# A change to a kernel

A Trainium2 kernel in raw Bass. Each change is traced through the code before it is run; then its result is given, and at the end why.

## The inputs

From the reference program:

~~~python
D_MODEL = 1024
BATCH = 1
SEQ = 256
DEPTH = 2
CTX_LEN = 256
GRID_W = 64
EPS = 1e-6
MLA_HEADS = 4
MLA_Q_RANK = 256
MLA_KV_RANK = 128
MLA_NOPE = 64
MLA_ROPE = 32
MLA_V = 64
ROPE_BASE = 10000.0
Q_BLOCK = 128
NA_HEADS = 4
NA_DIM = 64
NA_KR = 8
NA_KC = 16
ML_HEADS = 4
ML_QK = 64
ML_V = 128
ML_CHUNK = 128
N_EXPERTS = 16
D_EXPERT = 1024
EC_FACTOR = 2
MLA_W = MLA_HEADS * MLA_V
NA_W = NA_HEADS * NA_DIM
ML_W = ML_HEADS * ML_V
IN_SIZES = (MLA_Q_RANK, MLA_KV_RANK, MLA_ROPE,
            NA_W, NA_W, NA_W,
            ML_HEADS * ML_QK, ML_HEADS * ML_QK, ML_W, ML_W, 4 * ML_HEADS,
            3 * D_MODEL)
D_IN = sum(IN_SIZES)
kernel_name = 'hybrid_mla_natten_mlstm_ecmoe_diffusion'
_drawn_inputs = setup_inputs
def setup_inputs(seed: int = 0) -> dict:
    key = jax.random.key(seed)
    ks = iter(jax.random.split(key, 32))
    nrm = lambda shape, scale: jax.random.normal(next(ks), shape, jnp.float32) * scale
    L, D = DEPTH, D_MODEL
    f_bias = jnp.linspace(3.0, 6.0, ML_HEADS)
    gate_base = jnp.concatenate([jnp.zeros(ML_HEADS), f_bias, jnp.zeros(ML_HEADS), f_bias])
    return {
        'x': nrm((BATCH, SEQ, D), 1.0),
        'c': nrm((BATCH, D), 1.0),
        'ctx': nrm((BATCH, CTX_LEN, D), 1.0),
        'c_ctx': nrm((D,), 1.0),
        'w_mod': nrm((L, D, 6 * D), 0.5 * D ** -0.5),
        'b_mod': nrm((L, 6 * D), 0.02),
        'g_pre1': 1.0 + nrm((L, D), 0.02),
        'g_post1': 1.0 + nrm((L, D), 0.02),
        'g_pre2': 1.0 + nrm((L, D), 0.02),
        'g_post2': 1.0 + nrm((L, D), 0.02),
        'w_in': nrm((L, D, D_IN), D ** -0.5),
        'g_q': 1.0 + nrm((L, MLA_Q_RANK), 0.02),
        'g_kv': 1.0 + nrm((L, MLA_KV_RANK), 0.02),
        'w_uq': nrm((L, MLA_Q_RANK, MLA_HEADS, MLA_NOPE + MLA_ROPE), MLA_Q_RANK ** -0.5),
        'w_ukv': nrm((L, MLA_KV_RANK, MLA_HEADS, MLA_NOPE + MLA_V), MLA_KV_RANK ** -0.5),
        'rpb': nrm((L, NA_HEADS, 2 * NA_KR - 1, 2 * NA_KC - 1), 0.1),
        'b_ml_gates': gate_base + nrm((L, 4 * ML_HEADS), 0.1),
        'g_ml': 1.0 + nrm((L, ML_W), 0.02),
        'w_br_mla': nrm((L, MLA_W, D), MLA_W ** -0.5),
        'w_br_na': nrm((L, NA_W, D), NA_W ** -0.5),
        'w_br_ml': nrm((L, ML_W, D), ML_W ** -0.5),
        'w_out': nrm((L, D, D), D ** -0.5),
        'w_router': nrm((L, D, N_EXPERTS), D ** -0.5),
        'w_e1': nrm((L, N_EXPERTS, D, D_EXPERT), D ** -0.5),
        'w_e3': nrm((L, N_EXPERTS, D, D_EXPERT), D ** -0.5),
        'w_e2': nrm((L, N_EXPERTS, D_EXPERT, D), D_EXPERT ** -0.5),
    }
def setup_inputs(seed=0):
    import zlib
    import numpy as np
    out = dict(_drawn_inputs(seed))
    spreads = {}
    factors = {'g_post2': 3.091, 'g_q': 7.716, 'g_kv': 2.715, 'rpb': 5.281}
    for name, (base, spread) in spreads.items():
        noise = np.random.default_rng([zlib.crc32(name.encode()), seed]).standard_normal(out[name].shape)
        drawn = base * np.exp(spread * noise) if base else spread * noise
        out[name] = jnp.asarray(drawn.astype(out[name].dtype))
    for name, factor in factors.items():
        out[name] = (out[name] * factor).astype(out[name].dtype)
    return out
~~~

## The kernel

This version passes the check below. Parts that the changes do not touch are left out, as marked.

~~~python
from contextlib import ExitStack
import numpy as np
import concourse.bass as bass
from concourse import mybir
F32 = mybir.dt.float32
ALU = mybir.AluOpType
ACT = mybir.ActivationFunctionType
AX = mybir.AxisListType
P = 128
D = 1024
KD = D // P
CTX = 256
SEQ = 256
T = CTX + SEQ
# ... lines 15 to 29 left out
SLOT = 2048
BLK = SLOT // KD
# ... lines 32 to 43 left out
class Layer:
    def __init__(self, n):
        self.n = n
        self.streams = [0, 1] if n == 0 else [1]
        self.chunks = [2 * s + c for s in self.streams for c in range(2)]
        self.t0 = self.chunks[0] * P
        self.tq = slice(self.t0, T)
        self.nt = len(self.chunks)
        self.ns = len(self.streams)
        self.units = [(kind, 2 * hp + i, t) for kind in ("mla", "na") for hp in range(HEADS // 2) for t in self.chunks
                      for i in range(2)]
        self.pairs = [(h, d) for h in range(HEADS) for d in range(2)]
        self.M = CAP * self.ns
        self.NT = P // self.M
        self.NW = D // self.NT
UNITS0, PAIRS0 = 32, 8
LAYER0 = dict(
    params_mg=16, params=64, wgp_ready=1, wuqr_ready=1, v_ones=1, rel_loaded=16 * 2 * HEADS, rel_mm=1, rel_turned=1, rel_ready=1,
    n1_rstd=4, n1_xn=4, n1_tr=KD, n1_lat=KD, n1_ctx=KD, n2_rstd=4, router_scaled=1, shift_ready=1, xt_lo=4, xt_hi=4, xt_act=4, xt_dve=4,
    abs_f=1, log1p=1, rows_ready=1, rows_tr=1, cols_ready=1, sc_ready=HEADS, nm_ready=PAIRS0, e1_ready=4 * PAIRS0,
    exp_done=4 * PAIRS0, p_ready=PAIRS0, num_ready=2 * PAIRS0, num_used=2 * PAIRS0, head_rstd=1, hn_ready=1,
# ... lines 65 to 71 stand in the diff
    scattered=32, ya_added=33,
)
def before(name, l):
    return LAYER0[name] * l
SUMMED = {2: 6, 3: 15}
FIRST_SUMMED = [(0, 1), (2,), (3,), (4, 5), (6, 7), (), ()]
def mods_summed(l, u):
    return [(o, u - first) for o, first in SUMMED.items() if l == 0 and first <= u < first + KD]
def weight_loads(layer):
    loads = [("mod", *MOD_GROUPS[5 if layer else 0], k) for k in range(KD)]
    for c, ks in zip((C_MQ, C_MK, C_MV, C_MV + BLK, C_NQ, C_NK, C_NV), FIRST_SUMMED):
        loads.append(("in", layer, c, BLK))
        if layer == 0:
            loads += [("mod", *MOD_GROUPS[1], k) for k in ks]
    loads += [("in", layer, C_CKV, C_NQ - C_CKV)]
    loads += [("in", layer, c, BLK) for c in (C_CQ, C_MO, C_MO + BLK)]
    loads += [("in", layer, C_BG + m * D, BLK) for m in range(3)]
    loads += [("branch", layer, jp) for jp in range(2)]
    for jp in range(KD // 2):
        for m in range(3):
            if jp:
                loads += [("in", layer, C_BG + m * D + jp * BLK, BLK)]
# ... lines 94 to 98 left out
    loads += [("out", layer, nb) for nb in range(D // BLK)]
# ... lines 100 to 121 left out
def pj_index(l, name):
    return l * len(PROJECTIONS) + PROJECTIONS.index(name)
# ... lines 124 to 166 left out
def expert_load(l, e, m, q):
    return BASE[l] + len(ring_loads(l)) + EXPERT_LOADS.index((e, m, q))
def backbone(nc, x, c, ctx, c_ctx, w_mod, b_mod, g_pre1, g_post1, g_pre2, g_post2, w_in, g_q, g_kv, w_uq, w_ukv,
             rpb, b_ml_gates, g_ml, w_br_mla, w_br_na, w_br_ml, w_out, w_router, w_e1, w_e3, w_e2, rope, out):
    with ExitStack() as stack:
# ... lines 172 to 174 left out
        def sem(name):
            if name not in sems:
                sems[name] = stack.enter_context(nc.semaphore(name))
            return sems[name]
        layers = [Layer(0), Layer(1)]
        X = sb("X", 4, D)
# ... lines 181 to 207 left out
        stat = sb("stat", 64)
# ... lines 209 to 238 left out
        xn1 = view(12304, 4, D)
        junk1 = view(19968, D)
# ... lines 241 to 262 left out
        Ym = view(14336, 4, D)
        G1 = view(18432, 2, D)
        tmp1 = view(20480, D)
        junk_y = view(12288, D)
# ... lines 267 to 271 left out
        Yg = view(12288, 2, D)
        Ya = view(14336, 4, D)
        sghs, hids, hidTs = ([view(18432 + 512 * b, 512), view(18432 + 256 * b, 256)] for b in range(3))
        G2s = [view(8192, 2, D), view(7168, 2, D)]
        tmp2s = [view(10240, D), view(9216, D)]
        junk2 = view(18432, D)
# ... lines 278 to 290 left out
        ps = stack.enter_context(nc.psum_tensor("ps", [P, 8, 512], F32))
# ... lines 292 to 295 left out
        spare_slots = {**{f"mix{i}": view(SLOT * i, SLOT) for i in range(4)},
                       "ctx_rows": X[:, 0:2, :].rearrange("p a d -> p (a d)"), "mixer_consts": mixer_consts[:, 0:SLOT],
# ... lines 298 to 309 left out
        def _(sp):
# ... lines 311 to 316 left out
            for s, src in ((1, x), (0, ctx)):
                sp.dma_start(X[:, 2 * s:2 * s + 2, :], src.rearrange("a (c p) d -> p (a c) d", p=P)).then_inc(sem("x_loaded"), 16)
            def spare_free(l, name):
# ... lines 320 to 330 left out
                elif name == "ya0":
                    if l:
                        sp.wait_ge(sem("merged"), before("merged", l) + KD)
                    else:
                        sp.wait_ge(sem("x_post1"), 2)
                elif name in ("ya1", "gains"):
                    sp.wait_ge(sem("x_post1"), before("x_post1", l) + layers[l].nt)
                elif name == "yg":
                    sp.wait_ge(sem("n2_rstd"), before("n2_rstd", l) + layers[l].nt)
                    sp.wait_ge(sem("mod_summed"), 4)
                elif name == "xst1":
                    sp.wait_ge(sem("logit_parts"), before("logit_parts", l) + layers[l].nt)
                else:
                    sp.wait_ge(sem("wo_ready"), before("wo_ready", l) + 4 * layers[l].nt)
# ... lines 345 to 350 left out
            for l in range(2):
                n_ring, n_expert = BASE[l], BASE[l] + len(ring_loads(l))
                for (kind, lw, *a), j in issue_order(l):
# ... lines 354 to 362 left out
                    if kind == "branch":
# ... lines 364 to 368 left out
                        cols = slice(jp * BLK, (jp + 1) * BLK)
                        for k0, w in ((0, w_br_mla), (2, w_br_na), (4, w_br_ml)):
                            k1 = k0 + w.shape[1] // P
                            sp.dma_start(branches[jp % 2][:, k0:k1, :], w[lw, :, cols].rearrange("(k p) n -> p k n", p=P))\
# ... lines 373 to 379 left out
                    elif kind == "out":
                        load(n, w_slot(n).rearrange("p (k n) -> p k n", k=KD),
                             w_out[lw, :, a[0] * BLK:(a[0] + 1) * BLK].rearrange("(k p) n -> p k n", p=P))
# ... lines 383 to 387 left out
            for s in range(2):
                sp.wait_ge(sem("x_post2"), before("x_post2", 1) + s + 1)
                sp.dma_start(out[0, s * P:(s + 1) * P, :], X[:, 2 + s, :]).then_inc(sem("out_stored"), 16)
            sp.wait_ge(sem("out_stored"), 32)
        @block.gpsimd
        def _(pool):
# ... lines 394 to 451 left out
            for j in range(1, 4):
                own(pool.tensor_tensor(sum4[:, :], sum4[:, :], ident[:, 32 * j:32 * j + ROPE], ALU.add))
# ... lines 454 to 546 left out
            for l, L in enumerate(layers):
# ... lines 548 to 555 left out
                for g in range(GROUPS):
# ... lines 557 to 566 left out
                    if g == 0:
                        pool.wait_ge(used, expert_load(l, 3, 0, 3) + 1 if l else expert_load(l, 2, 0, 3) + 1)
                        pool.memset(Ya[:, 4 - L.nt:4, :], 0.0).then_inc(sem("ya_added"), 1)
# ... lines 570 to 575 left out
        def _(pe):
# ... lines 577 to 613 left out
            def mod_turn(o):
# ... lines 615 to 619 left out
                for b in range(4):
                    cols = slice(128 * b, 128 * b + 128) if g == 0 else paired(b)
                    mm = transpose(ps[:, 7, 128 * b:128 * b + 128], src[:, cols], P)
                mm.then_inc(sem("mod_tr"), 1)
            def norm_turn(l, which, src, chunks):
                n = f"n{which}"
                pe.wait_ge(sem(f"{n}_xn"), before(f"{n}_xn", l) + len(chunks))
# ... lines 627 to 675 left out
            for l, L in enumerate(layers):
# ... lines 677 to 794 left out
                if l == 0:
                    pe.wait_ge(sem("num_used"), len(L.pairs) * L.nt // 2)
# ... lines 797 to 811 left out
                pe.wait_ge(sem("num_used"), before("num_used", l) + len(L.pairs) * L.nt // 2)
# ... lines 813 to 917 left out
                for jp in range(KD // 2):
                    wb = branches[jp % 2]
                    pe.wait_ge(sem(f"branch_landed_{jp % 2}"), 48 * (2 * l + jp // 2 + 1))
                    for m in range(3):
                        if jp:
                            wg = blk(next_slot())
                        for half in range(2):
                            if u >= 3:
                                pe.wait_ge(sem("mg_used"), before("mg_used", l) + u - 2)
                            cols = slice(half * P, (half + 1) * P)
# ... lines 928 to 946 left out
                def spread_gate(which):
                    row = gate_row(l, which)
                    for si, s in enumerate(L.streams):
                        for half in range(2):
                            g = si * 2 + half
                            if which == 1 and g >= 2:
                                pe.wait_ge(sem("g1_taken"), before("g1_taken", l) + g - 1)
# ... lines 954 to 959 left out
                for t in L.chunks:
                    for nb in range(D // BLK):
                        if o >= 6:
                            pe.wait_ge(sem("wo_taken"), before("wo_taken", l) + o - 5)
                        for k in range(KD):
                            mm = pe.matmul(ps[:, o % 6, 0:BLK], merged[:, k, t * P:(t + 1) * P], wo[nb][:, k, :],
                                           start=k == 0, stop=k == KD - 1)
                            if k == 0 and t == L.chunks[-1] and nb:
                                mm.then_inc(used, 1)
                        mm.then_inc(sem("wo_ready"), 1)
                        o += 1
                    if t == L.chunks[0]:
# ... lines 972 to 975 left out
                pe.wait_ge(sem("wo_ready"), before("wo_ready", l) + o)
                pe.nop().then_inc(used, 1)
                pe.wait_ge(sem("router_scaled"), l + 1)
                pe.wait_ge(sem("g1_taken"), before("g1_taken", l) + 2 * L.ns)
                for si, s in enumerate(L.streams):
# ... lines 981 to 983 left out
                pe.wait_ge(sem("wo_taken"), before("wo_taken", l) + o)
                def turn_rows(j):
                    t, b = L.chunks[j], 4 * (j % 2)
                    pe.wait_ge(sem("x_post1"), before("x_post1", l) + j + 1)
# ... lines 988 to 990 left out
                    for k in range(KD):
                        mm = transpose(ps[:, b + k // 4, k % 4 * P:(k % 4 + 1) * P], X[:, t, paired(k)], P)
# ... lines 993 to 995 left out
                def logit_parts(j):
                    t = L.chunks[j]
# ... lines 998 to 1004 left out
                def logit_sums(j):
                    t = L.chunks[j]
                    at = (t % 2 * L.ns + L.streams.index(t // 2)) * N_EXP
# ... lines 1008 to 1012 left out
                for j in range(L.nt):
                    turn_rows(j)
                    if L.nt == 4 and j == 0:
                        continue
                    for i in ([0, 1] if L.nt == 4 and j == 1 else [j]):
# ... lines 1018 to 1035 left out
                M, NT, NW = L.M, L.NT, L.NW
                nb, NB_ = NW // P, 4 * L.ns
                def gather(g, pieces):
# ... lines 1039 to 1041 left out
                    for b, si in pieces:
                        s = L.streams[si]
                        if l == 0 and g == 0 and s:
                            pe.wait_ge(sem("mod_row"), 5)
                        for i in range(4):
                            k = 4 * b + i
                            for c2 in range(2):
                                mm = pe.matmul(ps[:, 4 + 2 * s + b, i * P:(i + 1) * P], X[:, 2 * s + c2, paired(k)],
                                               Srs[l][:, si, c2, :], start=c2 == 0, stop=c2 == 1)
                        mm.then_inc(sem("gathered"), 1)
                def turn_gates(g):
                    pe.wait_ge(sem("weighted"), before("weighted", l) + g + 1)
                    if g == GROUPS - 1:
                        pe.wait_ge(sem("g2_taken"), before("g2_taken", l) + 2 * L.ns)
# ... lines 1056 to 1093 left out
                def turn_units(e):
                    pe.wait_ge(sem("hid_ready"), before("hid_ready", l) + e + 1)
                    for b in range(nb):
                        mm = transpose(ps[:, 2, b * P:(b + 1) * P], hids[l][:, paired(b)], P)
                    mm.then_inc(sem("hid_tr"), 1)
                def expert_out(e):
# ... lines 1100 to 1102 left out
                    for q in range(4):
                        w = next_slot().rearrange("p (k n) -> p k n", k=2)
                        for k in range(2):
                            kk = 2 * q + k
                            lhs = hidTs[l][:, (kk % nb) * P + (kk // nb) * M:(kk % nb) * P + (kk // nb) * M + M]
# ... lines 1108 to 1146 left out
        def _(act):
# ... lines 1148 to 1152 left out
            def copy(o, i):
                return act.activation(o, i, ACT.Copy)
            def rstd(o, i, n):
                own(act.activation(o, i, ACT.Ln, bias=eps_t[:, 0:1], scale=1.0 / n))
                return act.activation(o, o, ACT.Exp, scale=-0.5)
            def exp_ln():
                act.preload_act_table_set("natural_log_exp_and_others")
            def mod_cols(o):
# ... lines 1161 to 1163 left out
                copy(modT[:, l, g, :, :, :], src).then_inc(sem("mod_col"), 1)
            def norm_stat(which, t, junk):
                own(act.activation(junk, X[:, t, :], ACT.Square, accum_out=stat[:, t:t + 1]))
                rstd(stat[:, t:t + 1], stat[:, t:t + 1], D).then_inc(sem(f"n{which}_rstd"), 1)
# ... lines 1168 to 1189 left out
            own(copy(vcol[:, 0:30], ps[:, 7, 0:30]))
            for s, at in ((1, 0), (0, 8)):
                ins = copy(cT[:, :, s:s + 1], vcol[:, at:at + 8].rearrange("p (k a) -> p k a", a=1))
            ins.then_inc(sem("vcol_ready"), 1)
            exp_ln()
            for l, L in enumerate(layers):
                tq, nt = L.tq, L.nt
# ... lines 1197 to 1202 left out
                if l == 0:
                    for k in range(KD):
                        act.wait_ge(sem("n1_tr"), k + 1)
                        copy(hT[:, k, 0:CTX], ps[:, k % 2, 0:CTX]).then_inc(sem("raw_ctx"), 1)
# ... lines 1207 to 1233 left out
                copy(gcol, ps[:, 4, 0:256].rearrange("p (t r) -> p t r", t=4))
# ... lines 1235 to 1253 left out
                act.wait_ge(sem("num_used"), before("num_used", l) + len(L.pairs) * nt // 2)
                act.wait_ge(sem("act_own"), done[0])
                for t in L.chunks:
                    for h in range(HEADS):
                        ins = act.activation(E[0][:, t, 0:ML_V], hml[:, t, h, :], ACT.Square,
                                             accum_out=stat[:, 16 + 4 * t + h:17 + 4 * t + h])
                        own(ins)
                a = stat[:, 16 + 4 * L.chunks[0]:32]
                rstd(a, a, ML_V).then_inc(sem("head_rstd"), 1)
                b = bank(l, "ckv")
                copy(ckv, b)
                took(act.activation(sq[:, 2, :], b, ACT.Square))
                took_plain(kr_parts, bank(l, "kr_parts"))
                for c2 in range(2):
                    b = bank(l, f"cq{c2}")
                    copy(cq[:, c2, tq], b[:, tq])
                    took(act.activation(sq[:, c2, tq], b[:, tq], ACT.Square))
                b = bank(l, "kr")
                copy(kT[64:96, :, 0:CTX], b[64:96, 0:CTX].rearrange("p (a t) -> p a t", a=1).to_broadcast([32, HEADS, CTX]))
                copy(kr_a, b[64:96, CTX:T])
                took(copy(kr_b, b[96:128, 0:SEQ]))
                for j, (name, n_) in ((1, ("ckv_sum", P)), (0, ("cq_sum", Q_RANK))):
                    b = bank(l, name)
                    cols = tq if j == 0 else slice(0, T)
                    own(act.activation(rs2[j][:, cols], b[:, cols], ACT.Ln, bias=eps_t[:, 0:1], scale=1.0 / n_))
                    took(act.activation(rs2[j][:, cols], rs2[j][:, cols], ACT.Exp, scale=-0.5))
# ... lines 1280 to 1287 left out
                for hp in range(HEADS // 2):
                    b = bank(l, f"k{hp}")
                    copy(kT[0:64, 2 * hp, :], b[0:64, :])
# ... lines 1291 to 1297 left out
                def pt_copy(i):
# ... lines 1299 to 1302 left out
                    copy(PT[i % 2][:, 0:n_], ps[:, 2 + i % 2, 0:n_]).then_inc(sem("attn_pt"), 1)
                nu = len(L.units)
                for i in range(nu + 1):
                    if i < nu:
# ... lines 1307 to 1310 left out
                        act.activation(Pa[i % 2][:, 0:n_], ps[:, i % 2, 0:n_], ACT.Exp, bias=stat[:, 32 + i % 2:33 + i % 2],
                                       accum_out=stat[:, 34 + i % 2:35 + i % 2]).then_inc(sem("attn_exp"), 1)
# ... lines 1313 to 1325 left out
                    act.activation(sg_m[u % 3][:, tq], src[:, tq], ACT.Sigmoid).then_inc(sem("mg_sig"), 1)
                    if l == 0 and u in (8, 17):
                        mod_cols(1 if u == 8 else 2)
                exp_ln()
                def gate_rows_taken(which, G):
                    for si, s in enumerate(L.streams):
                        for half in range(2):
                            act.wait_ge(sem(f"g{which}_ready"), before(f"g{which}_ready", l) + 2 * si + half + 1)
                            copy(G[:, s, 512 * half:512 * half + 512], ps[:, gate_bank(which, 2 * si + half), :]).then_inc(sem(f"g{which}_taken"), 1)
                def post_stat(which, t, Y, junk):
                    own(act.activation(junk, Y[:, t, :], ACT.Square, accum_out=stat[:, 40 + t:41 + t]))
                    rstd(stat[:, 40 + t:41 + t], stat[:, 40 + t:41 + t], D).then_inc(sem(f"post{which}_rstd"), 1)
                o = 0
                for j, t in enumerate(L.chunks):
                    for nb in range(4):
                        if j and nb == 3:
# ... lines 1342 to 1355 stand in the diff
                        .then_inc(sem("xt_act"), 1)
                def parts_taken(j):
                    cols = slice(L.chunks[j] * P, (L.chunks[j] + 1) * P)
                    act.wait_ge(sem("logit_parts"), before("logit_parts", l) + j + 1)
                    copy(lgT[:, cols], ps[:, 2, cols]).then_inc(sem("lgT_ready"), 1)
                if nt == 4:
                    rows_turned(0)
                    rows_turned(1)
                    parts_taken(0)
                    parts_taken(1)
                    rows_turned(2)
                    parts_taken(2)
                else:
                    rows_turned(0)
                    parts_taken(0)
                tl = L.chunks[-1]
                act.wait_ge(sem("x_post1"), before("x_post1", l) + nt)
                own(act.activation(junk_y, X[:, tl, :], ACT.Square, accum_out=stat[:, tl:tl + 1]))
                rows_turned(nt - 1)
                rstd(stat[:, tl:tl + 1], stat[:, tl:tl + 1], D).then_inc(sem("n2_rstd"), 1)
                parts_taken(nt - 1)
# ... lines 1377 to 1379 left out
                NW = L.NW
                def scale_rows(g):
                    for si, s in enumerate(L.streams):
                        for c2 in range(2):
# ... lines 1384 to 1388 left out
                            act.activation(Srs[l][:, si, c2, :], hots[l][:, si, c2, :], ACT.Identity, scale=stat[:, t:t + 1])\
# ... lines 1390 to 1403 left out
                for e in range(N_EXP + 1):
# ... lines 1405 to 1409 left out
                    if e:
                        act.wait_ge(sem("hid_tr"), before("hid_tr", l) + e)
                        copy(hidTs[l][:, 0:NW], ps[:, 2, 0:NW]).then_inc(sem("hidT_ready"), 1)
# ... lines 1413 to 1419 left out
                    if at == 3:
                        act.wait_ge(sem("gt_tr"), before("gt_tr", l) + g + 1)
                        copy(GT[:, 0:L.ns, :], ps[:, 4, 0:256 * L.ns].rearrange("p (s t) -> p s t", s=L.ns))\
# ... lines 1423 to 1426 left out
                for j, t in enumerate(L.chunks):
                    act.wait_ge(sem("ya_added"), before("ya_added", l) + 4 * L.ns * (GROUPS - 1) + 2 * (j + 1) + 1)
                    post_stat(2, t, Ya, junk2)
        @block.vector
        def _(dve):
# ... lines 1432 to 1436 left out
            def mod_row(o):
# ... lines 1438 to 1444 left out
                own(dve.tensor_tensor(dst, ps[:, 6, :], b_row[:, :], ALU.add))
                dve.scalar_tensor_tensor(out=dst, in0=dst, scalar=one_add[:, g:g + 1], in1=g_row[:, :],
                                         op0=ALU.add, op1=ALU.mult).then_inc(sem("mod_row"), 1)
            def mod_part(o, k):
                n = ring_loads(0).index(("mod", *MOD_GROUPS[o], k))
# ... lines 1450 to 1456 left out
                for s in range(2):
                    if k:
                        ins = dve.scalar_tensor_tensor(out=acc[s], in0=w_slot(n), scalar=cT[:, k, s:s + 1], in1=acc[s],
                                                       op0=ALU.mult, op1=ALU.add)
                    else:
                        ins = dve.tensor_scalar(acc[s], w_slot(n), cT[:, k, s:s + 1], None, ALU.mult)
                ins.then_inc(sem("mod_part"), 1)
            def mod4_part(k):
# ... lines 1465 to 1468 left out
                for j in range(4):
                    cols = slice(512 * j, 512 * j + 512)
                    if k:
                        ins = dve.scalar_tensor_tensor(out=mod4_acc[j], in0=w[:, cols], scalar=cT[:, k, 1:2], in1=mod4_acc[j],
                                                       op0=ALU.mult, op1=ALU.add)
                    else:
                        ins = dve.tensor_scalar(mod4_acc[j], w[:, cols], cT[:, k, 1:2], None, ALU.mult)
                ins.then_inc(sem("mod_part"), 1)
            def norm_rows(l, which, j, t, dst):
                n = f"n{which}"
                dve.wait_ge(sem(f"{n}_rstd"), before(f"{n}_rstd", l) + j + 1)
                a, b = dst[:, t, :], X[:, t, :]
                if which == 2:
                    a, b = a.rearrange("p (q k i) -> p q k i", q=4, k=2), b.rearrange("p (q i k) -> p q k i", q=4, k=2)
                dve.tensor_scalar(a, b, stat[:, t:t + 1], None, ALU.mult).then_inc(sem(f"{n}_xn"), 1)
            def norm_lat(l, which, hdst):
                n = f"n{which}"
                sc, sh = ((SC1, SH1), (SC2, SH2))[which - 1]
                for k in range(KD):
                    dve.wait_ge(sem(f"{n}_tr"), before(f"{n}_tr", l) + k + 1)
                    dve.tensor_scalar(hdst[:, k, CTX:T], ps[:, 2 + k % 2, 0:SEQ], mod_col(l, sc, k, 1), mod_col(l, sh, k, 1),
                                      ALU.mult, ALU.add).then_inc(sem(f"{n}_lat"), 1)
            dve.wait_ge(sem("consts_ready"), 1)
            for l, L in enumerate(layers):
                tq, nt = L.tq, L.nt
                for t in range(4):
                    norm_rows(l, 1, t, t, xn1)
                if l == 0:
# ... lines 1497 to 1502 left out
                    for k in range(KD):
                        v = hT[:, k, CTX:T]
                        dve.tensor_scalar(v, v, mod_col(0, SC1, k, 1), mod_col(0, SH1, k, 1), ALU.mult, ALU.add)\
# ... lines 1506 to 1513 left out
                fg = slice(64, 128)
                dve.scalar_tensor_tensor(out=rA[fg, :], in0=rF[fg, :], scalar=-1.0, in1=rF[fg, :],
                                         op0=ALU.mult, op1=ALU.max).then_inc(sem("abs_f"), 1)
# ... lines 1517 to 1519 left out
                own(dve.tensor_tensor_scan(out=rF[fg, :], data0=ones[fg, 0:1].to_broadcast([64, T]), data1=rS[fg, :],
                                           initial=0.0, op0=ALU.mult, op1=ALU.add))
# ... lines 1522 to 1525 left out
                for d in range(2):
                    rows = slice(32 * d, 32 * d + 32)
# ... lines 1528 to 1533 left out
                    dve.tensor_tensor(natural(R3[:, 1, :]), plain(rF), plain(rM), ALU.add)
                    ins = dve.tensor_scalar(natural(R3[:, 2, :]), plain(rM), -1.0, None, ALU.mult)
# ... lines 1536 to 1540 left out
                def exponents(u):
                    h, d = L.pairs[u]
                    dve.wait_ge(sem("nm_ready"), before("nm_ready", l) + u + 1)
                    if u >= 2:
                        dve.wait_ge(sem("num_ready"), before("num_ready", l) + (u - 1) * (nt // 2))
                    for s in range(4):
# ... lines 1547 to 1549 left out
                        dve.scalar_tensor_tensor(out=E[u % 2][:, s, t0 * P:t1 * P], in0=ps[:, 3 + d, t0 * P:t1 * P],
                                                 scalar=gcol[:, s, r:r + 1], in1=mask[:, m:m + (t1 - t0) * P],
                                                 op0=ALU.add, op1=ALU.min).then_inc(sem("e1_ready"), 1)
                def weigh(u):
                    h, d = L.pairs[u]
                    dve.wait_ge(sem("sc_ready"), before("sc_ready", l) + h + 1)
                    for s in range(4):
# ... lines 1557 to 1561 left out
                        ins = dve.tensor_tensor(e, sc, e, ALU.mult)
                    ins.then_inc(sem("p_ready"), 1)
                def head_out(u):
                    h, d = L.pairs[u]
                    r = 32 * d + h
                    for pi in range(nt // 2):
                        o = u * (nt // 2) + pi
                        ta = L.chunks[2 * pi]
                        b = ps[:, 5 + o % 2, 0:258].rearrange("p (t v) -> p t v", t=2)
                        den = b[:, :, ML_V:ML_V + 1]
                        z = stat[:, 48:50].rearrange("p (t v) -> p t v", v=1)
                        dve.wait_ge(sem("num_ready"), before("num_ready", l) + o + 1)
                        own(dve.scalar_tensor_tensor(out=z, in0=den, scalar=-1.0, in1=enm[:, ta:ta + 2, r:r + 1],
                                                     op0=ALU.mult, op1=ALU.max))
                        own(dve.scalar_tensor_tensor(out=z, in0=den, scalar=1.0, in1=z, op0=ALU.mult, op1=ALU.max))
                        own(dve.reciprocal(z, z))
                        for ti in range(2):
                            hh = hml[:, ta + ti, h, :]
                            if d == 0:
                                ins = dve.tensor_scalar(hh, b[:, ti, 0:ML_V], stat[:, 48 + ti:49 + ti], None, ALU.mult)
                            else:
                                ins = dve.scalar_tensor_tensor(out=hh, in0=b[:, ti, 0:ML_V], scalar=stat[:, 48 + ti:49 + ti],
                                                               in1=hh, op0=ALU.mult, op1=ALU.add)
# ... lines 1585 to 1595 left out
                c0 = L.chunks[0]
                hv = hml[:, c0:4, :, :].rearrange("p t h v -> p (t h) v")
                rb = stat[:, 16 + 4 * c0:32].rearrange("p (a v) -> p a v", v=1).to_broadcast([P, 4 * nt, ML_V])
                dve.wait_ge(sem("head_rstd"), before("head_rstd", l) + 1)
                dve.tensor_tensor(hv, hv, rb, ALU.mult).then_inc(sem("hn_ready"), 1)
# ... lines 1601 to 1605 left out
                own(dve.tensor_tensor(kr_a, kr_a, cos, ALU.mult))
                own(dve.tensor_tensor(kr_b, kr_b, sin, ALU.mult))
                def heads(a):
                    return a.rearrange("p (a t) -> p a t", a=1).to_broadcast([32, HEADS, SEQ])
                dve.tensor_tensor(kT[64:96, :, CTX:T], heads(kr_a), heads(kr_b), ALU.add)
                dve.wait_ge(sem("proj_taken"), pj_index(l, "cq_sum") + 1)
                for c2 in range(2):
                    at = COL_GQ + 2 * l + c2
                    dve.scalar_tensor_tensor(out=cq[:, c2, tq], in0=cq[:, c2, tq], scalar=vcol[:, at:at + 1],
                                             in1=rs2[0][:, tq], op0=ALU.mult, op1=ALU.mult)
                dve.scalar_tensor_tensor(out=ckv, in0=ckv, scalar=vcol[:, COL_GKV + l:COL_GKV + l + 1],
                                         in1=rs2[1], op0=ALU.mult, op1=ALU.mult).then_inc(sem("lowrank_ready"), 1)
# ... lines 1618 to 1620 left out
                for h in range(HEADS):
                    dve.wait_ge(sem("hm_tr"), before("hm_tr", l) + h + 1)
                    at = COL_GML + 4 * l + h
                    dve.tensor_scalar(mT[:, h, tq], ps[:, 4 + h % 2, tq], vcol[:, at:at + 1], None, ALU.mult)\
                        .then_inc(sem("hm_taken"), 1)
                dve.wait_ge(sem("hm_taken"), before("hm_taken", l) + HEADS)
                def gate_head(h):
                    dve.wait_ge(sem("proj_taken"), pj_index(l, f"mo{h}") + 1)
                    dve.tensor_tensor(mT[:, h, tq], mT[:, h, tq], sgo[:, h, tq], ALU.mult).then_inc(sem("mlstm_out"), 1)
# ... lines 1630 to 1633 left out
                own(dve.tensor_tensor(ql, ql, heads(cos), ALU.mult))
                own(dve.tensor_tensor(qrt[64:96, :, :], qrt[64:96, :, :], heads(sin), ALU.mult))
                dve.tensor_tensor(ql, ql, qrt[64:96, :, :], ALU.add).then_inc(sem("roped"), 1)
                gate_head(2)
                gate_head(3)
                def row_max(i):
# ... lines 1640 to 1642 left out
                    if kind == "na" and t >= 2:
# ... lines 1644 to 1646 left out
                        own(dve.tensor_tensor(loc, loc, BT[:, h, d0:d0 + 4, :].rearrange("p d c -> p (d c)"), ALU.add))
                    dve.tensor_reduce(stat[:, 32 + i % 2:33 + i % 2], ps[:, i % 2, 0:n_], AX.X, ALU.max, negate=True)\
                        .then_inc(sem("attn_max"), 1)
                def normalise(i):
                    n_ = T if L.units[i][2] >= 2 else CTX
                    dve.wait_ge(sem("attn_exp"), before("attn_exp", l) + i + 1)
                    own(dve.reciprocal(stat[:, 36 + i % 2:37 + i % 2], stat[:, 34 + i % 2:35 + i % 2]))
                    dve.tensor_scalar(Pa[i % 2][:, 0:n_], Pa[i % 2][:, 0:n_], stat[:, 36 + i % 2:37 + i % 2], None, ALU.mult)\
# ... lines 1655 to 1668 left out
                for u in range(24):
# ... lines 1670 to 1673 left out
                    if m == 0:
                        dve.tensor_tensor(dst, sg_m[u % 3][:, tq], ps[:, 3 + u % 3, tq], ALU.mult).then_inc(sem("mg_used"), 1)
                    else:
                        dve.tensor_tensor(tmp_m[:, tq], sg_m[u % 3][:, tq], ps[:, 3 + u % 3, tq], ALU.mult)\
                            .then_inc(sem("mg_used"), 1)
                        dve.wait_ge(sem("mg_used"), before("mg_used", l) + u + 1)
                        ins = dve.tensor_tensor(dst, dst, tmp_m[:, tq], ALU.add)
                        if m == 2:
                            ins.then_inc(sem("merged"), 1)
                            dve.wait_ge(sem("merged"), before("merged", l) + 2 * jp + half + 1)
                        else:
                            own(ins)
                    if l == 0 and u == 15:
                        mod_row(2)
                    for o, k in mods_summed(l, u):
                        mod_part(o, k)
                if l == 0:
                    mod_row(3)
                def post(which, j, t, Y, G, tmp):
                    s = t // 2
                    if t % 2 == 0:
                        dve.wait_ge(sem(f"g{which}_taken"), before(f"g{which}_taken", l) + 2 * L.streams.index(s) + 2)
                    dve.wait_ge(sem(f"post{which}_rstd"), before(f"post{which}_rstd", l) + j + 1)
                    own(dve.scalar_tensor_tensor(out=tmp, in0=Y[:, t, :], scalar=stat[:, 40 + t:41 + t], in1=G[:, s, :],
# ... lines 1698 to 1703 stand in the diff
                def rows_turned(j):
                    dve.wait_ge(sem("xt_hi"), before("xt_hi", l) + j + 1)
                    dve.tensor_copy(XTs[l][:, L.chunks[j], 4:KD, :], ps[:, 4 * (j % 2) + 1, :].rearrange("p (k t) -> p k t", k=4))\
                        .then_inc(sem("xt_dve"), 1)
                def logits_of(j):
                    t = L.chunks[j]
                    si = L.streams.index(t // 2)
                    a = t % 2 * ns + si
                    dve.wait_ge(sem("logits"), before("logits", l) + j + 1)
                    dve.wait_ge(sem("n2_rstd"), before("n2_rstd", l) + j + 1)
                    dve.scalar_tensor_tensor(out=lg[:, a, :], in0=ps[:, 3 + 4 * (j % 2), a * N_EXP:(a + 1) * N_EXP],
                                             scalar=stat[:, t:t + 1], in1=shl[:, si, :],
                                             op0=ALU.mult, op1=ALU.add).then_inc(sem("logits_used"), 1)
                for j, t in enumerate(L.chunks[:-1]):
# ... lines 1718 to 1727 stand in the diff
                for j in range(nt // 2, nt - 1):
                    rows_turned(j)
                for j in range(nt - 1):
                    logits_of(j)
                rows_turned(nt - 1)
                logits_of(nt - 1)
                dve.wait_ge(sem("logits_used"), before("logits_used", l) + nt)
                def per_token(at):
                    return stat[:, at:at + 2 * ns].rearrange("p (a e) -> p a e", e=1).to_broadcast([P, 2 * ns, N_EXP])
                own(dve.tensor_reduce(stat[:, 52:52 + 2 * ns], lgs, AX.X, ALU.max, negate=True))
                dve.tensor_tensor(lgs, lgs, per_token(52), ALU.add).then_inc(sem("lg_shift"), 1)
                dve.wait_ge(sem("lg_exp"), before("lg_exp", l) + 1)
                own(dve.tensor_reduce(stat[:, 56:56 + 2 * ns], lgs, AX.X, ALU.add))
                own(dve.reciprocal(stat[:, 60:60 + 2 * ns], stat[:, 56:56 + 2 * ns]))
                dve.tensor_tensor(af, lgs, per_token(60), ALU.mult).then_inc(sem("aff_ready"), 1)
                if l == 0:
# ... lines 1744 to 1750 left out
                own(dve.tensor_tensor_scan(out=affT[0:R, :], data0=ones[0:R, 0:1].to_broadcast([R, SEQ]), data1=msk[0:R, :],
                                           initial=0.0, op0=ALU.mult, op1=ALU.add))
                own(dve.tensor_tensor(csum[0:R, :], affT[0:R, :], msk[0:R, :], ALU.mult))
                dve.tensor_scalar(csum[0:R, :], csum[0:R, :], -1.0, None, ALU.add).then_inc(sem("rank_ready"), 1)
# ... lines 1755 to 1770 left out
                NW, NB_ = L.NW, 4 * ns
                def gathered_lat(g):
                    for k in range(KD):
# ... lines 1774 to 1776 left out
                        ins = dve.tensor_scalar(XSTs[l][g % 2][:, k, :, (ns - 1) * CAP:ns * CAP],
                                                ps[:, 6 + b, i * P:(i + 1) * P].rearrange("p (e j) -> p e j", e=GROUP),
                                                mod_col(l, SC2, k, 1), mod_col(l, SH2, k, 1), ALU.mult, ALU.add)
                        if i == 3:
                            ins.then_inc(sem("xs_lat"), 1)
                def scatter_add(g):
                    for o in range(NB_):
                        si, c2, half = o // 4, (o // 2) % 2, o % 2
                        y = Ya[:, 2 * L.streams[si] + c2, half * 512:(half + 1) * 512]
                        dve.wait_ge(sem("scattered"), before("scattered", l) + g * NB_ + (o + 1))
                        dve.tensor_tensor(y, y, ps[:, 4 + o % 4, :], ALU.add).then_inc(sem("ya_added"), 1)
                gathered_lat(0)
                for e in range(N_EXP + 1):
# ... lines 1790 to 1796 left out
                    if e < N_EXP:
                        dve.wait_ge(sem("silu"), before("silu", l) + e + 1)
                        dve.wait_ge(used, expert_load(l, e, 1, 3) + 1)
                        dve.tensor_tensor(hids[l][:, 0:NW], sghs[l][:, 0:NW], ps[:, 1, 0:NW], ALU.mult)\
# ... lines 1801 to 1811 left out
                for j, t in enumerate(L.chunks):
                    post(2, j, t, Ya, G2s[l], tmp2s[l])
                if l == 0:
                    dve.wait_ge(sem("x_post2"), 4)
def mod_loaded(o):
    l = 1 if o == 5 else 0
    return BASE[l] + ring_loads(l).index(("mod", *MOD_GROUPS[o], KD - 1)) + 1
# ... lines 1819 to 1823 left out
def gathered_by(L, g, b, si):
    return before("gathered", L.n) + 2 * L.ns * g + gather_pieces(L, g).index((b, si)) + 1
# ... lines 1826 to 1839 left out
def paired(b):
    return slice(2 * P * (b // 2) + b % 2, 2 * P * (b // 2) + 2 * P, 2)
# ... lines 1842 to 1846 left out
def kernel(**inputs):
# ... lines 1848 to 1860 left out
    args.append(nc.dram_tensor("out_0_dram", (1, SEQ, D), _mybir.dt.from_np(_np.dtype("float32")), kind="ExternalOutput").ap())
# ... lines 1862 to 1864 left out
~~~

## The check

Each version is built for the chip and then run in the instruction-level simulator with its race detector on. The run must end, and the outputs must be finite and agree with the reference within bounds. A version can fail by a data race, a semaphore race, a deadlock, NaN or inf, wrong values, a read of memory that it has not written, or a refusal by the build. The simulator fills memory that was never written with NaN and refuses most reads of bytes that still belong to an earlier tile.

## Change 1, to the kernel above

~~~diff
--- before.py
+++ after.py
@@ -65,7 +65,7 @@
     hm_tr=HEADS, mlstm_out=HEADS, hm_taken=HEADS, lowrank_ready=1, roped=1,
     attn_score=UNITS0, attn_max=UNITS0, attn_exp=UNITS0, attn_p=UNITS0, attn_tr=UNITS0, attn_pt=UNITS0,
     attn_v=UNITS0 // 2, attn_o=UNITS0 // 2, mg_gate=18, mg_sig=24, mg_branch=24, mg_used=24, merged=KD,
-    wo_ready=16, wo_taken=16, g1_ready=4, g1_taken=4, g2_ready=4, g2_taken=4, post1_rstd=4, post2_rstd=4,
+    wo_ready=16, wo_squared=16, wo_taken=16, post1_summed=4, g1_ready=4, g1_taken=4, g2_ready=4, g2_taken=4, post1_rstd=4, post2_rstd=4,
     x_post1=4, x_post2=4, logit_parts=4, lgT_ready=4, logits=4, logits_used=4, lg_shift=1, lg_exp=1, aff_ready=1, affT_tr=1, rank_ready=1, rank_tr=1,
     hot_ready=16, rows_scaled=16, weighted=4, gathered=16, gt_tr=4, gt_ready=4, xs_lat=8, xs_ctx=8, silu=N_EXP,
     hid_ready=N_EXP, hid_tr=N_EXP, hidT_ready=N_EXP, y_taken=N_EXP,
@@ -1342,14 +1342,16 @@
                             act.wait_ge(sem("x_post1"), before("x_post1", l) + j)
                             norm_stat(2, L.chunks[j - 1], junk_y)
                         act.wait_ge(sem("wo_ready"), before("wo_ready", l) + o + 1)
-                        copy(Ym[:, t, nb * BLK:(nb + 1) * BLK], ps[:, o % 6, 0:BLK]).then_inc(sem("wo_taken"), 1)
+                        at = 16 + 4 * t + nb
+                        act.activation(Ym[:, t, nb * BLK:(nb + 1) * BLK], ps[:, o % 6, 0:BLK], ACT.Square, accum_out=stat[:, at:at + 1])\
+                            .then_inc(sem("wo_squared"), 1)
                         o += 1
                     if j == 0:
                         if l == 0:
                             mod_cols(3)
                         gate_rows_taken(1, G1)
-                    act.wait_ge(sem("wo_taken"), before("wo_taken", l) + o)
-                    post_stat(1, t, Ym, junk_y)
+                    act.wait_ge(sem("post1_summed"), before("post1_summed", l) + j + 1)
+                    rstd(stat[:, 40 + t:41 + t], stat[:, 40 + t:41 + t], D).then_inc(sem("post1_rstd"), 1)
                 def rows_turned(j):
                     act.wait_ge(sem("xt_lo"), before("xt_lo", l) + j + 1)
                     copy(XTs[l][:, L.chunks[j], 0:4, :], ps[:, 4 * (j % 2), :].rearrange("p (k t) -> p k t", k=4))\
@@ -1698,6 +1700,23 @@
                                                  op0=ALU.mult, op1=ALU.mult))
                     dve.tensor_tensor(X[:, t, :], X[:, t, :], tmp, ALU.add).then_inc(sem(f"x_post{which}"), 1)
                     dve.wait_ge(sem(f"x_post{which}"), before(f"x_post{which}", l) + j + 1)
+                def post1(j, t):
+                    s = t // 2
+                    if t % 2 == 0:
+                        dve.wait_ge(sem("g1_taken"), before("g1_taken", l) + 2 * L.streams.index(s) + 2)
+                    for nb in range(4):
+                        o = 4 * j + nb
+                        cols = slice(nb * BLK, (nb + 1) * BLK)
+                        dve.wait_ge(sem("wo_squared"), before("wo_squared", l) + o + 1)
+                        if nb == 3:
+                            dve.tensor_reduce(stat[:, 40 + t:41 + t], stat[:, 16 + 4 * t:20 + 4 * t], AX.X, ALU.add)\
+                                .then_inc(sem("post1_summed"), 1)
+                        dve.tensor_tensor(Ym[:, t, cols], ps[:, o % 6, 0:BLK], G1[:, s, cols], ALU.mult).then_inc(sem("wo_taken"), 1)
+                    dve.wait_ge(sem("wo_taken"), before("wo_taken", l) + 4 * (j + 1))
+                    dve.wait_ge(sem("post1_rstd"), before("post1_rstd", l) + j + 1)
+                    dve.scalar_tensor_tensor(out=X[:, t, :], in0=Ym[:, t, :], scalar=stat[:, 40 + t:41 + t], in1=X[:, t, :],
+                                             op0=ALU.mult, op1=ALU.add).then_inc(sem("x_post1"), 1)
+                    dve.wait_ge(sem("x_post1"), before("x_post1", l) + j + 1)
                 ns = L.ns
                 R = N_EXP * ns
                 lgs, af = lg[:, 0:2 * ns, :], aff[:, 0:2 * ns, :]
@@ -1718,10 +1737,10 @@
                     if l == 0:
                         for k in ((0, 1, 2, 3), (4, 5), (6, 7))[j]:
                             mod4_part(k)
-                    post(1, j, t, Ym, G1, tmp1)
+                    post1(j, t)
                 for j in range(nt // 2):
                     rows_turned(j)
-                post(1, nt - 1, L.chunks[-1], Ym, G1, tmp1)
+                post1(nt - 1, L.chunks[-1])
                 dve.wait_ge(sem("shift_ready"), l + 1)
                 own(dve.tensor_reduce(shl[:, 0:ns, :], ps[:, 6, 0:P * ns].rearrange("p (s k e) -> p s e k", s=ns, k=KD),
                                       AX.X, ALU.add))
~~~

### Trace

**Step 1. The diff, hunk by hunk.**
- Hunk 1 (table): adds `wo_squared=16` and `post1_summed=4` to `LAYER0`, the per-layer offsets used by `before`.
- Hunk 2 (ACT): the `copy` of `ps[:, o % 6, 0:BLK]` into `Ym` becomes a `Square` with `accum_out=stat[:, 16+4t+nb]`, and it increments `wo_squared` instead of `wo_taken`. The wait on `wo_taken` and the call `post_stat(1, ...)` go. A wait on `post1_summed` and an `rstd` on `stat[:, 40+t]` that increments `post1_rstd` come in.
- Hunk 3 (DVE): new `post1(j, t)`. It touches `g1_taken`, `wo_squared`, `post1_summed`, `wo_taken`, `post1_rstd`, `x_post1`, PSUM banks 0 to 5, `G1`, `Ym`, `X` and `stat`.
- Hunk 4 (DVE): `post(1, ...)` becomes `post1(...)`, once in the loop over `L.chunks[:-1]` and once for the last chunk, with `rows_turned(j)` for `range(nt // 2)` still between them.

**Step 2. Table counts.** In layer 0, nt = 4, so `wo_squared` gets 4·4 = 16 increments and `post1_summed` gets 4. `wo_taken` gets 16 from DVE and `post1_rstd` gets 4 from ACT. All match `LAYER0`, so the layer 1 thresholds have the right offsets.

**Step 3. The new ACT instruction.** It reads fp32 PSUM and writes SBUF, with an accumulator output into one fp32 column. The Trainium skill, page "ScalarE: Activation LUTs", lists Square as an activation function and allows an accumulator output. Columns run from 16+0 to 16+15 = 31. Did anything still need columns 16 to 31? They held the head statistics, read by DVE at `dve.tensor_tensor(hv, hv, rb, ALU.mult)`. That read feeds `hn_ready`, the head transposes, `mT`, the branch products and `merged`, and only then `wo_ready`. The rewrite comes later, so the bytes are free.

**Step 4. The sum and the rstd.** For j=0, t=0 in layer 0, DVE at nb=3 has waited for `wo_squared` ≥ 4, so columns 16 to 19 are written. It reduces [P,4] to [P,1] in column 40 and increments `post1_summed` to 1. ACT waits for 1, runs Ln through `own`, then Exp, and increments `post1_rstd`. DVE waits for `post1_rstd` ≥ 1 before using column 40 as a scalar. Each transfer has a semaphore behind it.

**Step 5. `Ym` written twice.** ACT writes the squares into `Ym[:, t, cols]`, then DVE writes `ps * G1` over them after `wait_ge(wo_squared, o+1)`. The final `scalar_tensor_tensor` reads `Ym[:, t, :]` after `wo_taken` ≥ 4(j+1), which covers the same-engine read after write. In value, X + rstd · (y·G1) equals the old X + (y·rstd·G1) up to rounding.

**Step 6. PSUM banks.** Does PE overwrite a bank that DVE still reads? PE at o=6 waits for `wo_taken` ≥ 1, which is DVE's read of o=0 in bank 0, and that read itself came after ACT's Square of o=0. At o=15, bank 3, it waits for 10, which covers o=9. ACT and DVE reads of one bank are serialized by `wo_squared`. No collision follows. `ps * G1` has only one PSUM input, which VectorE allows.

**Step 7. The first chunks, run for progress (layer 0).** PE issues o=0..3 without a `wo_taken` wait. ACT squares four blocks, then takes the gate rows. DVE in `post1(0, 0)` waits for `g1_taken` ≥ 2, then `wo_squared` 1 to 4, and brings `wo_taken` to 4. ACT at j=1, nb=3 waits for `x_post1` ≥ 1, which DVE gives after `post1_rstd` 1, already produced at the end of ACT's j=0. The middle trip j=2 is alike: ACT at nb=3 needs `x_post1` ≥ 2, which needs `post1_rstd` ≥ 2. As far as these waits go, three trips complete. PE's progress now also rests on `mod4_part(k)`, which precedes each `post1` on DVE. Where the group 4 loads stand in the issue order is in left-out lines, so nothing is concluded from that.

**Step 8. The last chunk.** `wo_taken` used to come from ACT, ahead of any row transposition. Who gives increments 13 to 16 now? After `post1(2, 2)`, `wo_taken` stands at 12. DVE then runs:

`for j in range(nt // 2): rows_turned(j)`

whose first instruction is `dve.wait_ge(sem("xt_hi"), before("xt_hi", l) + j + 1)`, that is `xt_hi` ≥ 1. Only afterwards comes `post1(nt - 1, L.chunks[-1])`, which holds the four remaining `wo_taken` increments.

On PE, o=12..15 need `wo_taken` ≥ 7, 8, 9 and 10, all met by 12, so `wo_ready` reaches 16. PE then reaches:

`pe.wait_ge(sem("wo_taken"), before("wo_taken", l) + o)`

with o = 16, a wait for 16 against a value of 12. `turn_rows` is defined below this line, and its calls stand in `for j in range(L.nt): turn_rows(j)`, later in PE's order. The `xt_hi` increment itself is in left-out lines, but DVE's `rows_turned` copies bank `4 * (j % 2) + 1`, which only `turn_rows` fills from `X`, so those transposes must precede it.

**Step 9. Can another engine break the cycle?** ACT at j=3 squares o=12, 13 and 14. At nb=3 `x_post1` ≥ 3 is met by `post1(2, 2)`, so it squares o=15. It then waits for `post1_summed` ≥ 4, which only `post1(3, 3)` gives. It has no `wo_taken` increment left. So:
- DVE waits for `xt_hi` ≥ 1 from PE.
- PE waits for `wo_taken` ≥ 16 from DVE.
- ACT waits for `post1_summed` ≥ 4 from DVE.

In the former code ACT's copies raised `wo_taken` to 16 with no need of DVE's last post, so PE could turn rows 0 and 1 while DVE waited. Moving the increment behind `rows_turned` closes the loop. The engines take their streams in order, so no schedule avoids it.

**Step 10. The layer 1 form.** With nt = 2, `post1(0, 2)` brings the layer's count to 4. `rows_turned(0)` then waits, while PE waits for 8. The same cycle exists there, but layer 0 stops first.

**Step 11. Remaining regions.** `ya0` is freed in layer 0 at `x_post1` ≥ 2, after `Ym` chunks 0 and 1 are read. `ya1` and `gains` wait for all chunks, which covers the later `Ym` and `G1` reads. `tmp1` is simply unused. None of these adds a fault.

**Step 12. Weighing.** The arithmetic, statistics, bank handover and overwrite of `Ym` hold. The handover of `wo_taken` to DVE leaves PE waiting for 16 while DVE, at 12, waits for transposes that PE places after that wait. This is certain on every schedule and is met in layer 0 before any output is stored. The forecast is a deadlock.

Verdict before the run: it deadlocks (chance of passing: 2 in 100).

### Result

The version deadlocked.

~~~text
DeadlockException: Deadlock detected!
simulate(): machine quiescent with 22 timeline(s) still parked — deadlock:
  core 0 I-1275: parked on SemWait { wait: SyncWait { sync_type: semaphore, id: 126, ant_name: Some("logit_parts"), wait_mode: sem_ge_imm, wait_value: Some(4), wait_reg: None }, receive_overhead_ns: 8 }
  core 0 I-237: parked on SemWait { wait: SyncWait { sync_type: semaphore, id: 120, ant_name: Some("x_post1"), wait_mode: sem_ge_imm, wait_value: Some(4), wait_reg: None }, receive_overhead_ns: 0 }
  core 0 I-2891: parked on SemWait { wait: SyncWait { sync_type: semaphore, id: 196, ant_name: Some("wo_taken"), wait_mode: sem_ge_imm, wait_value: Some(16), wait_reg: None }, receive_overhead_ns: 12 }
  core 0 I-8164: parked on SemWait { wait: SyncWait { sync_type: semaphore, id: 232, ant_name: Some("post1_summed"), wait_mode: sem_ge_imm, wait_value: Some(4), wait_reg: None }, receive_overhead_ns: 8 }
[cut]
~~~

## Trying a fix

Steps 8 and 9 found this: the message's `wo_taken` 16 is PE's wait there and `post1_summed` 4 is ACT's; the cut omits the remaining waits. Running the last `post1` before `rows_turned(0)` supplies both and keeps the fused arithmetic; returning `wo_taken` to ACT would release unread banks.

~~~diff
--- before.py
+++ after.py
@@ -1739,7 +1739,7 @@
                             mod4_part(k)
                     post1(j, t)
+                post1(nt - 1, L.chunks[-1])
                 for j in range(nt // 2):
                     rows_turned(j)
-                post1(nt - 1, L.chunks[-1])
                 dve.wait_ge(sem("shift_ready"), l + 1)
                 own(dve.tensor_reduce(shl[:, 0:ns, :], ps[:, 6, 0:P * ns].rearrange("p (s k e) -> p s e k", s=ns, k=KD),
~~~

The last `post1` needs only `wo_squared` up to 16 and ACT's fourth `post1_rstd`, neither of which waits for a transposition. It brings `wo_taken` to 16, so PE reaches `turn_rows`; layer 1 does the same with 8. Counts and addresses stay as they were. The risk is a race in code that the deadlock kept from running, or an unseen wait in left-out lines; both look unlikely. Chance of passing: 89 in 100.

The patched version passed the check.

The run confirms that the reordered streams end in both layers, with no race reported and outputs within bounds; the patched version was not run on a chip. The patch cures the fault and keeps the fused `post1`. It gives up DVE's first `rows_turned` copies ahead of the last `post1`. Splitting `post1` after its four `wo_taken` increments, with the copies between the halves, could keep those copies ahead of the last update of `X`; this was not run.

## Why change 1 failed

The deciding rule comes from the code: each engine meets its waits in program order, so an increment must not stand behind a wait that can be met only after it. In the passing kernel ACT's `copy` raised `wo_taken` without DVE's last `post`, which protected the same order of `rows_turned` and `post`. A chip would hang too: the Trainium skill, page "Debugging Trainium Hangs", names an unsatisfiable set of semaphore waits as a usual cause of hangs. This was not run on a chip.

The trace in hindsight. Step 8 decided it, and step 9 closed the escape through ACT; the cycle they give holds. One clause of step 8 is too broad: `turn_rows` is not alone in filling those banks from `X`, since `gather` also writes bank 5 from `X`, later in PE's order. The wait that decides is for `rows_turned(0)`, which copies bank 1, so the conclusion stands. Step 8 rested partly on left-out lines, since the `xt_hi` increment is not printed; the copy from bank `4 * (j % 2) + 1` supports the inference. DVE's own parked wait is not among the printed lines of the message; the passing patch, which moves only the last `post1` call ahead of `rows_turned(0)`, bears the inference out. Step 7 left the place of the group 4 loads open; the later parks show that the first three chunks got through. Step 10, on layer 1, was not reached in the failing version; the patched version ran through that layer. The runs showed no second fault.

To carry over. When a semaphore's increment moves to another engine, or to a later place in its own stream, check the waits that now stand before it against every waiter that needs it, especially where work for the last chunk was placed behind results that the waiter produces later.
